# A change to a kernel

A Trainium2 kernel in raw Bass. Each change is traced through the code before it is run; then its result is given, and at the end why.

## The inputs

From the reference program:

~~~python
D_MODEL = 1024
BATCH = 1
SEQ = 256
DEPTH = 1
D_MIX = D_MODEL
D_CONV = D_MIX // 2
CONV_GROUPS = 8
CONV_GROUP_DIM = D_CONV // CONV_GROUPS
CONV_WIDTH = 3
GDN_HEADS = 4
GDN_HEAD_DIM = (D_MIX - D_CONV) // GDN_HEADS
GDN_WIDTH = GDN_HEADS * GDN_HEAD_DIM
GDN_CONV_WIDTH = 4
GDN_CHUNK = 64
D_FF = 2816
NORM_EPS = 1e-6
D_IN_PROJ = 3 * D_CONV + 4 * GDN_WIDTH + 2 * GDN_HEADS
CONV_DIM = 1024
CONV_KERNEL = 31
N_HEADS = 8
QK_NOPE_DIM = 128
QK_ROPE_DIM = 64
V_HEAD_DIM = 128
Q_LORA_RANK = 384
KV_LORA_RANK = 256
ROPE_THETA = 10000.0
Q_BLOCK = 128
D_FF_2 = 4 * D_MODEL
N_BRANCHES = 2
EPS = 1e-6
IN_WIDTHS = (2 * CONV_DIM, Q_LORA_RANK, KV_LORA_RANK, QK_ROPE_DIM, N_BRANCHES * D_MODEL)
IN_DIM = sum(IN_WIDTHS)
IN_SPLIT = tuple(int(v) for v in np.cumsum(IN_WIDTHS)[:-1])
_drawn_inputs = setup_inputs
def setup_inputs(seed=0):
    out = dict(first_inputs(seed))
    for name, value in second_inputs(seed + 1).items():
        if name != "x":
            out[name + "_2"] = value
    return out
def setup_inputs(seed=0):
    import zlib
    import numpy as np
    out = dict(_drawn_inputs(seed))
    spreads = {}
    factors = {'gdn_A_log': 3.783,
     'gdn_dt_bias': 8.0,
     'gdn_out_norm': 3.848,
     'ffn2_norm': 3.378,
     'b_ada_2': 3.886,
     'g_pre_mix_2': 7.503,
     'g_post_mix_2': 8.0,
     'g_pre_mlp_2': 8.0,
     'g_post_mlp_2': 8.0,
     'conv_b_2': 52.902,
     'conv_norm_g_2': 7.974,
     'conv_norm_b_2': 64.0,
     'q_norm_g_2': 8.0,
     'kv_norm_g_2': 8.0}
    for name, (base, spread) in spreads.items():
        noise = np.random.default_rng([zlib.crc32(name.encode()), seed]).standard_normal(out[name].shape)
        drawn = base * np.exp(spread * noise) if base else spread * noise
        out[name] = __import__('jax').numpy.asarray(drawn.astype(out[name].dtype))
    for name, factor in factors.items():
        out[name] = (out[name] * factor).astype(out[name].dtype)
    return out
~~~

## The kernel

This version passes the check below. Parts that the changes do not touch are left out, as marked.

~~~python
from contextlib import ExitStack
import math
import numpy as np
import concourse.bass as bass
from concourse import mybir
F32 = mybir.dt.float32
F32R = mybir.dt.float32r
BF16 = mybir.dt.bfloat16
I32 = mybir.dt.int32
ACT = mybir.ActivationFunctionType
ALU = mybir.AluOpType
AX_X = mybir.AxisListType.X
P = 128
T = 256
D = 1024
KT = D // P
# ... lines 17 to 26 left out
TAPS = 31
PAD = TAPS - 1
NH = 8
NOPE = 128
ROPE = 64
Q_LAT = 384
KV_LAT = 256
D_MLP = 4096
MLP_STEPS = D_MLP // 256
# ... lines 36 to 42 left out
SLOTS = 3
SLAB = 2048
ADA_TILES = 6 * KT
ADA_STEPS = ADA_TILES // 2
ADA_MLP = 4
ADA_EARLY = ADA_STEPS - ADA_MLP
# ... lines 49 to 69 left out
STAGE_ROWS = tuple(_rows)
# ... lines 71 to 120 left out
def slab_plan():
# ... lines 122 to 138 left out
    for k in range(1, MLP_STEPS):
        plan.extend([("mlp_in", k), ("mlp_out", k - 1)])
    plan.append(("mlp_out", MLP_STEPS - 1))
    return plan
SEQUENCES = {
# ... lines 144 to 147 left out
    "head_parts": (("mask", 2), ("q", 6), ("k", 4), ("v", 4)),
    "squares": (("n1_sq", 2), ("n2_sq", 4), ("n3_sq", 4), ("f_sq", 4)),
    "gate_steps": (("ab_abs", 1), ("ab_one", 1), ("g_cum", 1), ("b_low", 1), ("g_low", 1)),
    "gate_curves": (("picks", 1), ("ab_exp", 1), ("ab_ln", 1), ("beta", 2), ("g_high", 1), ("grp_picks", 1)),
    "scale_rows": (("qk_row", 1), ("short_row", 1), ("o_row", 1)),
# ... lines 153 to 162 stand in the diff
    "hidden_silu": (("ffn1_silu", FF_STEPS), ("ffn2_silu", FF_STEPS)),
    "hidden": (("ffn1_h", FF_STEPS), ("ffn2_h", FF_STEPS), ("mlp_sq", MLP_STEPS)),
    "hidden_high": (("ffn1_fh", FF_STEPS), ("ffn2_fh", FF_STEPS), ("mlp_fh", MLP_STEPS)),
    "hidden_low": (("ffn1_fl", FF_STEPS), ("ffn2_fl", FF_STEPS), ("mlp_fl", MLP_STEPS)),
}
# ... lines 168 to 174 left out
SLAB_OF = {entry: s for s, entry in enumerate(PLAN)}
FIRST = {}
for _s, (_phase, _step) in enumerate(PLAN):
    FIRST.setdefault(_phase, _s)
N_SLABS = len(PLAN)
MIX_COL = [1536, 1792, 2048, 2304, 2560, 2816, -1, 512, 768, 1024, 1280, 0, 256, 3072, 3328]
QUERY_BANKS = ((0, 1), (3, 6), (4, 5))
KEY_BANKS, VALUE_BANKS = (7, 0, 1, 3), (6, 7, 0, 1)
# ... lines 183 to 189 stand in the diff
    phase, step = PLAN[s]
    if phase == "mix" and step == MIX_AB:
        return 2
    if phase == "lat" and step == 2:
        return 3
# ... lines 195 to 203 left out
        self.engine, self.semaphore, self.n = engine, semaphore, 0
# ... lines 205 to 207 left out
    def sync(self):
        self.engine.wait_ge(self.semaphore, self.n)
# ... lines 210 to 216 left out
def two_blocks(nc, a):
    with ExitStack() as ctx:
# ... lines 219 to 224 left out
        wh = sb("wh", [P, SLOTS, SLAB], F32R)
        wl = sb("wl", [P, SLOTS, SLAB], F32R)
# ... lines 227 to 229 left out
        vec = sb("vec", [P, 4 * P + STAGE_ROWS[4]])
        ada_raw = sb("ada_raw", [P, KT, 256])
        ada_sum = sb("ada_sum", [P, 256])
        ada = sb("ada", [P, ADA_TILES])
        mods = sb("mods", [P, 4, KT])
# ... lines 235 to 238 left out
        fh = sb("fh", [P, 2, T], F32R)
        fl = sb("fl", [P, 2, T], F32R)
# ... lines 241 to 244 left out
        att_col = sb("att_col", [P, 16])
# ... lines 246 to 256 left out
        ps = [ctx.enter_context(nc.psum_tensor(f"ps{i}", [P, 512], F32)) for i in range(8)]
        def const(name, width, rows=P):
            return con[0:rows, C[name]:C[name] + width]
        ident, ones = const("ident", P), const("ones", P)
# ... lines 261 to 269 left out
        def pair(ap):
            return ap.rearrange("p (m t) -> p m t", m=2)
# ... lines 272 to 315 left out
        w_qn = w2(2048)
        qn = tiles(w_qn, KT)
        w_kn = w2(2048)
        kn = tiles(w_kn, KT)
# ... lines 320 to 322 left out
        w_v = w2(2048)
        v = tiles(w_v, 2)
# ... lines 325 to 329 left out
        lat = tiles(w_v[:, 0:5 * T], 5)
        lat_sq = tiles(w_qr[:, 0:5 * T], 5)
        v_sq = tiles(w_v, KT)
        ln_squares = tiles(w_qr, KT)
        f_squares = tiles(w_qr, KT)
        def scaled_input(t):
# ... lines 336 to 343 stand in the diff
        prob_t = [pt_mem[:, n * 3 * P:(n + 1) * 3 * P] for n in range(2)]
        gate_mem = {"gate_b": tiles(con[:, N_CONST_BOTH:N_CONST_BOTH + KT * T], KT), "gate_a": qn}
        assert used["w1"] <= 17600 and used["w2"] <= 13552, used
        def half_columns(m, i, second):
            return m.rearrange("p (a b s) -> p a b s", b=2, s=2 << i)[:, :, second, :]
# ... lines 349 to 352 left out
        last_high = {"ffn1": yl[:, 4:6, :], "ffn2": xh[:, 0:2, :], "mlp": xh[:, 0:2, :]}
        last_low = {"ffn1": yl[:, 6:8, :], "ffn2": xl[:, 0:2, :], "mlp": xl[:, 0:2, :]}
        named = {}
        def S(name):
            name = SHARED.get(name, (name, 0))[0]
            if name not in named:
                named[name] = sem("s_" + name)
            return named[name]
        def at(name, count):
            return S(name), count + SHARED.get(name, (name, 0))[1]
        slot_loaded = [sem(f"slot{i}_loaded") for i in range(SLOTS)]
        high_done = sem("high_done")
        low_done = sem("low_done")
        taken = sem("taken")
        s_vstep, s_astep, s_pstep = sem("vector_step"), sem("scalar_step"), sem("pool_step")
# ... lines 368 to 376 left out
        def _(sp):
# ... lines 378 to 380 left out
            def free(s):
                if not isinstance(s, int) or s >= SLOTS:
                    sp.wait_ge(low_done, s - SLOTS + 1)
# ... lines 384 to 386 left out
            def deep(s, slot_of, w, step):
                free(s)
                sp.dma_start(slot(slot_of, 2), rows[w][:, bass.ds(step * 2, 2), :]).then_inc(slot_loaded[slot_of % SLOTS], 16)
# ... lines 390 to 450 left out
            for n, c0 in enumerate(MIX_COL):
                s = FIRST["mix"] + n
                if n == MIX_AB:
                    free(s)
                    dst = raw[:, s % SLOTS, 0:KT * P].rearrange("p (k m) -> p k m", k=KT)
# ... lines 456 to 467 left out
            for s in range(FIRST["glu"], FIRST["mlp_in"]):
# ... lines 469 to 481 left out
                elif phase == "uq":
                    free(s)
                    for k in range(3):
                        dst = slot(s, 3)[:, k, :]
                        if n < 2:
                            dst, src = dst.rearrange("p (h c) -> p h c", h=4), uq[:, k, 4 * n:4 * n + 4, 0:NOPE]
                        else:
                            dst, src = dst.rearrange("p (h c) -> p h c", h=NH), uq[:, k, :, NOPE:NOPE + ROPE]
                        sp.dma_start(dst, src).then_inc(slot_loaded[s % SLOTS], 16)
                else:
                    free(s)
                    for k in range(2):
                        dst = slot(s, 2)[:, k, :].rearrange("p (h c) -> p h c", h=NH)
                        sp.dma_start(dst, ukv[:, k, :, n * P:(n + 1) * P]).then_inc(slot_loaded[s % SLOTS], 16)
            s0 = FIRST["mlp_in"]
            wide(s0, s0, "w_mlp_in_2", 0)
            with sp.Fori(0, ADA_MLP) as i:
                for r in range(SLOTS):
                    s = s0 + 1 + 2 * r
                    wide(s + i * 6, s, "w_mlp_in_2", i * 768 + 256 * (r + 1))
                    deep(s + 1 + i * 6, s + 1, "w_mlp_out_2", i * 3 + r)
                modulation(i + ADA_EARLY)
            for k in range(ADA_MLP * SLOTS + 1, MLP_STEPS):
                s = s0 + 2 * k - 1
# ... lines 506 to 512 stand in the diff
            sp.wait_ge(*at("stored", 64))
        @block.gpsimd
        def _(pool):
            ps_ = Steps(pool, s_pstep)
            pool.memset(zero[:, :], 0.0).then_inc(S("zero"), 1)
            pool.memset(qkvp[:, :, 0:3], 0.0).then_inc(S("pads"), 1)
            pool.memset(mpad[:, :, 0:2], 0.0).then_inc(S("pads"), 1)
            def modulation(step):
                flat = ada_raw[:, :, :].rearrange("p k m -> p (k m)")
                pool.wait_ge(*at("ada_loaded", step * 16 + 16))
                pool.tensor_tensor(ada_raw[:, :, :], ada_raw[:, :, :], c_act[:, :].unsqueeze(2).to_broadcast([P, KT, 256]),
                                   ALU.mult).then_inc(S("ada_part"), 1)
                pool.wait_ge(*at("ada_part", step * 3 + 1))
                pool.tensor_tensor(flat[:, 0:1024], flat[:, 0:1024], flat[:, 1024:2048], ALU.add).then_inc(S("ada_part"), 1)
                pool.wait_ge(*at("ada_part", step * 3 + 2))
                pool.tensor_tensor(flat[:, 0:512], flat[:, 0:512], flat[:, 512:1024], ALU.add).then_inc(S("ada_part"), 1)
# ... lines 529 to 531 left out
                pool.tensor_tensor(ada_sum[:, :], flat[:, 0:256], flat[:, 256:512], ALU.add).then_inc(S("ada_free"), 1)
            def squares(n, ready, dst, pairs=range(4)):
# ... lines 534 to 537 left out
            for b in range(4):
                pool.wait_ge(*(at("high_part", b + 1) if b < 3 else (high_done, 1)))
                some = slice(512 * b, 512 * b + 512)
                pool.tensor_tensor(wl[:, 0, some], raw[:, 0, some], wh[:, 0, some].bitcast(F32), ALU.subtract)\
                    .then_inc(S("low_part") if b < 3 else low_done, 1)
            squares("n1", "x_in", sq, (0, 1))
            pool.wait_ge(*at("c_act", 1))
            pool.wait_ge(low_done, 3)
# ... lines 546 to 553 left out
            for k in range(3):
                for t in range(4):
                    dst = cc if k == 0 else g_row
# ... lines 557 to 568 left out
            pool.dma_start(cosines.bitcast(I32), a["positions_2"].to_broadcast([P, T])).then_inc(S("pos_loaded"), 16)
# ... lines 570 to 599 left out
            for g, group in enumerate(POOL_TILES):
# ... lines 601 to 607 left out
                for k in range(1, last + 1):
                    if (g, k) in ACT_TAPS:
                        n = ACT_TAPS.index((g, k))
                        pool.wait_ge(*at("tap_scaled", n + 1))
                        pool.tensor_tensor(sums, sums, tap_mem[n % 3], ALU.add).then_inc(S("tap_added"), 1)
# ... lines 613 to 627 left out
        def _(act):
            st = Steps(act, s_astep)
            def cast(s):
                act.wait_ge(slot_loaded[s % SLOTS], landed(s))
                if s >= SLOTS:
                    act.wait_ge(taken, s - SLOTS + 1)
                n = slab_floats(s)
                act.activation(wh[:, s % SLOTS, 0:n], raw[:, s % SLOTS, 0:n], ACT.Copy).then_inc(high_done, 1)
            def cast_in_loop(s, i, per, count):
                act.wait_ge(slot_loaded[s % SLOTS], i * (16 * count) + landed(s))
                act.wait_ge(taken, i * per + (s - SLOTS + 1))
                act.activation(wh[:, s % SLOTS, :], raw[:, s % SLOTS, :], ACT.Copy).then_inc(high_done, 1)
            def norm_in(n, ready, gain):
                for t in range(KT):
                    if t % 2 == 0:
                        act.wait_ge(*at(ready, t // 2 + 1))
                    act.activation(xh[:, t, :], resid[:, t, :], ACT.Copy, scale=col(gain, t)).then_inc(S(n + "_xh"), 1)
            def high_pair(n, ready, gain, b, high):
                act.wait_ge(*at(ready, b + 1))
                for t in (2 * b, 2 * b + 1):
                    act.activation(high[:, t, :], resid[:, t, :], ACT.Copy, scale=col(gain, t)).then_inc(S(n + "_xh"), 1)
# ... lines 649 to 759 left out
            for u in range(UNITS):
                dst = k_dec[:, u * P:(u + 1) * P] if u < 4 else k_be[:, (u - 4) * P:(u - 3) * P]
                scale = cols[:, 20 + u:21 + u] if u < 4 else cols[:, 28 + u - 4:29 + u - 4]
# ... lines 763 to 768 left out
            for u in range(UNITS):
                act.activation(v_beta[:, u * P:(u + 1) * P], ps[2 + u // 4][:, (u % 4) * P:(u % 4 + 1) * P], ACT.Copy,
                               scale=cols[:, 8 + u:9 + u]).then_inc(S("v_nat"), 1)
# ... lines 772 to 885 left out
            for n in range(3):
# ... lines 887 to 891 left out
                dst = qn[:, 4 * n:4 * n + 4, :] if n < 2 else qr_raw[:, :, :]
# ... lines 893 to 898 left out
            for b, bank in enumerate(KEY_BANKS):
                act.activation(kn[:, 2 * b:2 * b + 2, :], pair(ps[bank][:, :]), ACT.Copy).then_inc(S("k"), 1)
            scale_taps(1)
            act.wait_ge(taken, s + 2)
# ... lines 903 to 905 left out
            def attn_exp(h):
# ... lines 907 to 909 left out
                for qt in range(2):
                    w = (qt + 1) * P
                    o = qt * P
                    act.activation(prob[h % 2][:, o:o + w], ps[h % 2][:, o:o + w], ACT.Exp,
                                   bias=att_col[:, 8 * (h % 2) + 2 + qt:8 * (h % 2) + 3 + qt],
                                   accum_out=att_col[:, 8 * (h % 2) + 4 + qt:8 * (h % 2) + 5 + qt]).then_inc(S("att_exp"), 1)
# ... lines 916 to 924 left out
            def attn_out(h):
                act.wait_ge(*at("att_o", h + 1))
                if h == 0:
                    act.wait_ge(taken, FIRST["ukv"] + 2)
                act.activation(yh[:, h, :], head_out(h), ACT.Copy).then_inc(S("o_yh"), 1)
            cast(s + 4)
            def late_logits(n, bank):
                phase, m = LATE_GATES[n]
                act.wait_ge(taken, SLAB_OF[LATE_GATES[n]] + 1)
                act.activation(gate_mem[phase][:, 2 * m:2 * m + 2, :], pair(bank[:, :]), ACT.Copy).then_inc(S("logits"), 1)
# ... lines 935 to 966 left out
            for b in range(4):
                act.wait_ge(*at("ln_cen", b + 1))
                act.activation(ln_squares[:, 2 * b:2 * b + 2, :], conv[:, 2 * b:2 * b + 2, :], ACT.Square).then_inc(S("ln_sq"), 1)
            root("ln", ps[1][:, 0:T], kr_raw, D)
            act.wait_ge(*at("f_kept", 1))
            act.activation(std[:, :], std[:, :], ACT.Sqrt, scale=1.0 / D, bias=eps).then_inc(S("f_std"), 1)
# ... lines 973 to 987 left out
            for n in range(4):
                s = FIRST["w_out"] + n
                act.wait_ge(taken, s + 1)
                act.activation(v_sq[:, 2 * n:2 * n + 2, :], pair(ps[4 + n % 2][:, :]), ACT.Square).then_inc(S("y_sq"), 1)
# ... lines 992 to 996 left out
            act.wait_ge(*at("y_std", 1))
            act.activation(y_eps, std[:, :], ACT.Square, scale=math.sqrt(D // P * EPS)).then_inc(S("y_eps"), 1)
            for b in range(4):
                act.wait_ge(*at("x3", b + 1))
                act.activation(v_sq[:, 2 * b:2 * b + 2, :], resid[:, 2 * b:2 * b + 2, :], ACT.Square).then_inc(S("x3_sq"), 1)
            act.wait_ge(*at("x3_stat", 1))
            act.activation(scale_m, ps[7][:, 0:T], ACT.Sqrt, scale=1.0 / D).then_inc(S("x3_std"), 1)
            act.activation(z_eps, ps[7][:, 0:T], ACT.Square, scale=math.sqrt(D // P * EPS) / D).then_inc(S("z_eps"), 1)
            act.wait_ge(*at("y_rstd", 1))
            for t in range(KT):
                act.wait_ge(*at("h2_f", t + 1))
                act.activation(xh[:, t, :], qn[:, t, :], ACT.Copy).then_inc(S("h2_xh"), 1)
                if t % 2:
                    half, tk = OUT_ORDER[t // 2]
                    act.wait_ge(*at("x3_turned", t // 2 + 1))
                    act.activation(upad_out[:, tk, half * 512:(half + 1) * 512], ps[t // 2][:, :], ACT.Copy,
                                   scale=inv_y_col[:, tk:tk + 1]).then_inc(S("x3_kept"), 1)
            cast(FIRST["w_out"] + 3 + 3)
            s0 = FIRST["mlp_in"]
            def square(count, high=fh):
                act.wait_ge(*at("mlp_relu", count))
                act.activation(high[:, :, :], pair(hid[:, 0, :]), ACT.Square).then_inc(S("mlp_fh"), 1)
            cast(s0 + 3)
            square(1)
            with act.Fori(0, (MLP_STEPS - 1) // SLOTS - 1) as i:
                for r in range(SLOTS):
                    s = s0 + 1 + 2 * r
                    cast_in_loop(s + 3, i, 6, 2)
                    act.wait_ge(taken, i * 6 + (s + 2))
                    square(i * 3 + (r + 2))
                    cast_in_loop(s + 4, i, 6, 2)
            for k in range(MLP_STEPS - SLOTS, MLP_STEPS):
                s = s0 + 2 * k - 1
                if s + 3 < N_SLABS:
                    cast(s + 3)
                if k < MLP_STEPS - 1:
                    act.wait_ge(taken, s + 2)
                    square(k + 1)
                else:
# ... lines 1036 to 1046 stand in the diff
            def sub(s):
                n = slab_floats(s)
                dve.wait_ge(high_done, s + 1)
                dve.tensor_tensor(wl[:, s % SLOTS, 0:n], raw[:, s % SLOTS, 0:n], wh[:, s % SLOTS, 0:n].bitcast(F32),
                                  ALU.subtract).then_inc(low_done, 1)
            def sub_in_loop(s, i, per):
                dve.wait_ge(high_done, i * per + (s + 1))
                dve.tensor_tensor(wl[:, s % SLOTS, :], raw[:, s % SLOTS, :], wh[:, s % SLOTS, :].bitcast(F32),
                                  ALU.subtract).then_inc(low_done, 1)
            def low_tiles(n, gain, tiles_of, high, low):
                for t in tiles_of:
                    dve.wait_ge(*at(n + "_xh", t + 1))
                    dve.scalar_tensor_tensor(low[:, t, :], resid[:, t, :], col(gain, t), high[:, t, :].bitcast(F32),
# ... lines 1060 to 1065 left out
            def inverse(n, dst, src):
                dve.wait_ge(*at(n + "_std", 1))
                dve.reciprocal(dst, src).then_inc(S(n + "_rstd"), 1)
# ... lines 1069 to 1087 left out
            def ffn(name, n):
                s0 = FIRST[name + "_gate"]
                gate_bank, up_bank = FF_BANKS[name]
                def gate(s, count):
                    dve.wait_ge(taken, s + 1)
                    scaled(pair(hid[:, 0, :]), ps[gate_bank]).then_inc(S(name + "_gate"), 1)
                def up(s, count):
                    dve.wait_ge(taken, s + 1)
                    scaled(pair(hid[:, 2, :]), ps[up_bank]).then_inc(S(name + "_up"), 1)
# ... lines 1097 to 1107 left out
                if name == "ffn1":
# ... lines 1109 to 1111 left out
                    ins.then_inc(S("vec"), 1)
# ... lines 1113 to 1135 left out
                for b in range(4):
                    if b < 3:
                        dve.wait_ge(*at(name + "_bank", b + 1))
                    else:
                        dve.wait_ge(taken, s + 1)
                    dve.scalar_tensor_tensor(resid[:, 2 * b:2 * b + 2, :], pair(ps[b][:, :]), 0.5,
                                             resid[:, 2 * b:2 * b + 2, :], ALU.mult, ALU.add).then_inc(S(name + "_resid"), 1)
# ... lines 1143 to 1149 left out
            dve.tensor_copy(vec[:, 4 * P:], ps[6][:, 0:STAGE_ROWS[4]]).then_inc(S("vec"), 1)
            dve.wait_ge(*at("vec", 1))
            for b in range(4):
# ... lines 1153 to 1156 left out
                dve.tensor_copy(resid[:, 2 * b:2 * b + 2, :], pair(ps[b][:, :])).then_inc(S("x_in"), 1)
            dve.wait_ge(low_done, 1)
# ... lines 1159 to 1172 left out
            def evac(n, dst):
                dve.wait_ge(taken, s0 + n + 1)
                scaled(dst, ps[4 + n % 2]).then_inc(S("mix_evac"), 1)
# ... lines 1176 to 1357 left out
            scale = ps[6][:, T:2 * T]
# ... lines 1359 to 1373 left out
            def convolve(n):
                for _ in range(min(n, len(taps_left))):
                    group, k = taps_left.pop(0)
                    for t in group:
# ... lines 1378 to 1380 left out
                        else:
                            dst = conv_sum(t) if k < TAPS - 1 else conv[:, t, :]
# ... lines 1383 to 1490 left out
            def mix_b(n):
                dve.wait_ge(taken, FIRST["attn_out"] + n + 1)
# ... lines 1493 to 1522 left out
            for n in range(4):
                s = FIRST["conv_out"] + n
                dve.wait_ge(taken, s + 1)
# ... lines 1526 to 1536 left out
            def gained(n, src, gain, done):
                for t in (2 * n, 2 * n + 1):
                    ins = dve.tensor_scalar(qn[:, t, :], src(t), mods[:, gain, t:t + 1], None, ALU.mult)
                ins.then_inc(S(done), 1)
# ... lines 1541 to 1546 left out
            dve.wait_ge(*at("y_std", 1))
            for b in range(4):
# ... lines 1549 to 1551 left out
                dve.tensor_tensor(resid[:, both, :], resid[:, both, :], qn[:, both, :], ALU.add).then_inc(S("x3"), 1)
            dve.wait_ge(*at("y_col", 1))
            dve.reciprocal(inv_y_col, tiles(ps[5][:, 0:2 * P], 2)[:, :, 0]).then_inc(S("y_rstd"), 1)
# ... lines 1555 to 1559 left out
            dve.wait_ge(*at("x3_std", 1))
            for n in range(KT + 1):
                if n < KT:
                    dve.scalar_tensor_tensor(qn[:, n, :], scale_m, ada[:, 24 + n:25 + n], qn[:, n, :], ALU.mult, ALU.add)\
# ... lines 1564 to 1568 left out
                dve.tensor_tensor(xl[:, t, :], qn[:, t, :], xh[:, t, :].bitcast(F32), ALU.subtract).then_inc(S("h2_xl"), 1)
            s0 = FIRST["mlp_in"]
            def relu(s):
                dve.wait_ge(taken, s + 1)
                dve.tensor_scalar(hid[:, 0, :], ps[4][:, :], 0.0, None, ALU.max).then_inc(S("mlp_relu"), 1)
            def rest(count, high=fh, low=fl):
# ... lines 1575 to 1578 left out
                dve.tensor_tensor(low[:, :, :], pair(hid[:, 1, :]), high[:, :, :].bitcast(F32), ALU.subtract)\
                    .then_inc(S("mlp_fl"), 1)
            def last_gate():
                g, r = VECS["b_ada_2"]
                gate = slice(2 * ADA_EARLY, ADA_TILES)
                dve.wait_ge(*at("ada_taken", ADA_STEPS))
# ... lines 1585 to 1592 stand in the diff
            sub(s0 + 3)
            with dve.Fori(0, (MLP_STEPS - 1) // SLOTS - 1) as i:
                for r in range(SLOTS):
                    s = s0 + 1 + 2 * r
                    relu(i * 6 + s)
# ... lines 1598 to 1600 left out
            for k in range(MLP_STEPS - SLOTS, MLP_STEPS):
# ... lines 1602 to 1605 left out
                if k < MLP_STEPS - 1:
                    rest(k + 1)
                else:
                    rest(k + 1, last_high["mlp"], last_low["mlp"])
                if s + 4 < N_SLABS:
# ... lines 1611 to 1627 stand in the diff
                     by_tile=False):
                slab = s if slab is None else slab
                pe.wait_ge(low_done, s + 1)
                n = KT * P * m_tiles
                h, l = (w[:, slab % SLOTS, 0:n].rearrange("p (k m) -> p k m", k=KT) for w in (wh, wl))
                order = [(m, k) for k in inputs for m in range(m_tiles)] if by_tile else \
                    [(m, k) for m in range(m_tiles) for k in inputs]
                for m, k in order:
                    if tile_ready is not None and m == 0:
                        pe.wait_ge(*at(tile_ready, tile_base(k)))
                    for j, (w, r) in enumerate(((h, x), (h, y), (l, x))):
                        mm = pe.matmul(bank[:, m * T:(m + 1) * T], w[:, k, m * P:(m + 1) * P], r[:, k, :],
                                       start=(m == 0 and k == 0 and j == 0), stop=(k == KT - 1 and j == 2),
                                       skip_group_check=True)
                if inputs[-1] == KT - 1:
                    mm.then_inc(taken, 1)
            def half_slab(s, m, bank):
                pe.wait_ge(low_done, s + 1)
                h, l = (w[:, s % SLOTS, :].rearrange("p (k m) -> p k m", k=KT) for w in (wh, wl))
                for k in range(KT):
                    for j, (w, r) in enumerate(((h, xh), (h, xl), (l, xh))):
                        mm = pe.matmul(bank[:, m * T:(m + 1) * T], w[:, k, m * P:(m + 1) * P], r[:, k, :],
                                       start=(m == 0 and k == 0 and j == 0), stop=(k == KT - 1 and j == 2),
                                       skip_group_check=True)
                if m:
                    mm.then_inc(taken, 1)
            def first_slab(bank):
                h, l = (w[:, 0, :].rearrange("p (k m) -> p k m", k=KT) for w in (wh, wl))
                for b in range(4):
                    if b in (1, 2):
                        turn_input(b + 1)
                    for k in (2 * b, 2 * b + 1):
                        pe.wait_ge(*at("n1_xl", k + 1))
                        for m in range(2):
                            for j, r in enumerate((xh, xl)):
                                pe.matmul(bank[:, m * T:(m + 1) * T], h[:, k, m * P:(m + 1) * P], r[:, k, :],
                                          start=(m == 0 and k == 0 and j == 0), stop=False, skip_group_check=True)
                    pe.wait_ge(*(at("low_part", b + 1) if b < 3 else (low_done, 1)))
                    for k in (2 * b, 2 * b + 1):
                        for m in range(2):
                            mm = pe.matmul(bank[:, m * T:(m + 1) * T], l[:, k, m * P:(m + 1) * P], xh[:, k, :],
                                           start=False, stop=(k == KT - 1), skip_group_check=True)
                mm.then_inc(taken, 1)
            def deep(s, slab=None):
                slab = s if slab is None else slab
                pe.wait_ge(low_done, s + 1)
                h, l = (w[:, slab % SLOTS, :].rearrange("p (k m) -> p k m", k=2) for w in (wh, wl))
                for k in range(2):
                    for m in range(KT):
# ... lines 1677 to 1682 stand in the diff
                    pe.matmul(ps[b][:, :], zero[0:1, 0:P], zero[0:1, :], start=True, stop=True, skip_group_check=True)
            def column_sums(n, src, k_tiles, out, ready, signal=True, by_pair=False):
                pe.wait_ge(*at(*ready))
                for k in range(k_tiles):
                    if by_pair and k % 2 == 0 and k:
                        pe.wait_ge(*at(ready[0], ready[1] + k // 2))
                    mm = pe.matmul(out, ones, src(k), start=(k == 0), stop=(k == k_tiles - 1), skip_group_check=True)
                if signal:
                    mm.then_inc(S(n + "_stat"), 1)
            def keep_busy(count, bank):
                for _ in range(count):
                    pe.matmul(ps[bank][:, 0:T], ones, con[:, C["levels"]:C["levels"] + T], start=True, stop=True,
                              skip_group_check=True)
            def one(k):
                return k + 1
            def modulate(step):
                pe.wait_ge(*at("ada_free", step + 1))
                for m in range(2):
                    mm = pe.matmul(ps[7][:, bass.ds(step * 2 + m, 1)], ada_sum[:, m * P:(m + 1) * P], ones[:, 0:1], start=True,
                                   stop=True, skip_group_check=True)
# ... lines 1703 to 1710 left out
            def ffn(name, n, high, low, prev_free):
# ... lines 1712 to 1752 left out
                pe.wait_ge(low_done, s + 1)
# ... lines 1754 to 1761 left out
                mm.then_inc(taken, 1)
# ... lines 1763 to 1795 left out
            def row_sums(n, name, tile_of, count, bank, ready):
                pe.wait_ge(*at(*ready))
                sel = const(name, 8 * count).rearrange("p (t r) -> p t r", r=8)
                for t in range(count):
                    mm = pe.matmul(bank[0:8, 0:T], sel[:, t, :], sq[:, tile_of + t, :], start=(t == 0), stop=(t == count - 1),
                                   skip_group_check=True)
# ... lines 1802 to 1891 left out
            for h in range(HEADS):
                mm = pe.matmul(unit(ps[1], h), unit(k_be, h), unit(tt_mat, HEADS + h), start=(h == 0), stop=True,
                               skip_group_check=True)
# ... lines 1895 to 1905 left out
            for h in range(HEADS):
                pe.matmul(unit(ps[1], h), unit(tt_mat, HEADS + h), unit(v_beta, HEADS + h), start=(h == 0), stop=False,
                          skip_group_check=True)
# ... lines 1909 to 1912 left out
            for h in range(HEADS):
                pe.matmul(unit(ps[2], h), unit(state, h), q_n[:, h, CH:2 * CH], start=(h == 0), stop=False, skip_group_check=True)
                mm = pe.matmul(unit(ps[2], h), unit(v_new, HEADS + h), unit(at_mat, HEADS + h), start=False, stop=True,
                               skip_group_check=True)
# ... lines 1917 to 1966 left out
            for n in range(3):
# ... lines 1968 to 1972 left out
                for m in range(4):
                    for k in range(3):
                        if n == 0 and m == 0:
                            pe.wait_ge(*at("lat_yl", k + 1))
                        for j, (w, r) in enumerate(((h, yh), (h, yl), (l, yh))):
                            mm = pe.matmul(ps[QUERY_BANKS[n][m // 2]][:, (m % 2) * T:(m % 2 + 1) * T], w[:, k, m * P:(m + 1) * P],
                                           r[:, k, :], start=(m % 2 == 0 and k == 0 and j == 0), stop=(k == 2 and j == 2),
                                           skip_group_check=True)
# ... lines 1981 to 1987 left out
            for m in range(NH):
                for k in range(2):
                    for j, (w, r) in enumerate(((h, yh), (h, yl), (l, yh))):
                        mm = pe.matmul(ps[KEY_BANKS[m // 2]][:, (m % 2) * T:(m % 2 + 1) * T], w[:, k, m * P:(m + 1) * P],
                                       r[:, 3 + k, :], start=(m % 2 == 0 and k == 0 and j == 0), stop=(k == 1 and j == 2),
                                       skip_group_check=True)
            mm.then_inc(taken, 1)
            pe.wait_ge(*at("q", 6))
            for b in range(2):
                pe.matmul(pair(ps[4 + b][:, :]), swap, qr_raw[:, 2 * b:2 * b + 2, :], start=True, stop=True).then_inc(S("q_swap"), 1)
            pe.wait_ge(low_done, s + 2)
            h, l = (w[:, (s + 1) % SLOTS, :].rearrange("p (k m) -> p k m", k=2) for w in (wh, wl))
            for b, bank in enumerate(VALUE_BANKS):
                tk, half = b // 2, b % 2
# ... lines 2002 to 2007 left out
            mm.then_inc(taken, 1)
# ... lines 2009 to 2029 left out
            def weigh(h):
# ... lines 2031 to 2034 left out
                pe.matmul(bank[:, 0:T], v[:, 0, h * P:(h + 1) * P], prob_t[h % 2][:, 0:T], start=True, stop=False,
                          skip_group_check=True)
                pe.matmul(bank[:, P:T], v[:, 1, h * P:(h + 1) * P], prob_t[h % 2][:, T:T + P], start=False, stop=True,
                          skip_group_check=True).then_inc(S("att_o"), 1)
# ... lines 2039 to 2071 left out
            def norm_sums(n):
                if n == 1:
                    pe.wait_ge(*at("conv_done", 1))
                    pe.wait_ge(*at("att_exp", 2 * NH))
                    for k in range(KT):
                        mm = pe.matmul(ps[0][:, 0:T], ones, conv[:, k, :], start=(k == 0), stop=(k == KT - 1),
                                       skip_group_check=True)
# ... lines 2079 to 2083 left out
            def y_sums(n):
                for b in ((), (0,), (1,), (2, 3))[n]:
                    pe.wait_ge(*at("y_sq", b + 1))
                    for k in (2 * b, 2 * b + 1):
                        mm = pe.matmul(ps[6][:, 0:T], ones, v_sq[:, k, :], start=(k == 0), stop=(k == KT - 1),
                                       skip_group_check=True)
                if n == 3:
                    mm.then_inc(S("y_stat"), 1)
            pe.wait_ge(*at("ln_rstd", 1))
# ... lines 2093 to 2095 left out
            pe.wait_ge(*at("y_std", 1))
# ... lines 2097 to 2101 left out
            def x3_sums(b):
                pe.wait_ge(*at("x3_sq", b + 1))
                for k in (2 * b, 2 * b + 1):
                    mm = pe.matmul(ps[7][:, 0:T], ones, v_sq[:, k, :], start=False, stop=(k == KT - 1), skip_group_check=True)
                if b == 3:
                    mm.then_inc(S("x3_stat"), 1)
            def turn_x3(n):
                half, tk = OUT_ORDER[n]
                pe.wait_ge(*at("x3", 2 * half + 2))
                for t in range(4 * half, 4 * half + 4):
                    mm = pe.transpose(ps[n][:, (t % 4) * P:(t % 4 + 1) * P], resid[:, t, tk * P:(tk + 1) * P], ident)
# ... lines 2113 to 2122 left out
            pe.wait_ge(*at("x3_kept", 4))
            clear_sums()
            with pe.Fori(0, ADA_MLP) as i:
                for r in range(SLOTS):
                    s = s0 + 1 + 2 * r
# ... lines 2128 to 2167 stand in the diff
        "g_post_mlp_2", "w_in_2", "conv_w_2", "conv_b_2", "conv_norm_g_2", "conv_norm_b_2", "w_conv_out_2",
        "q_norm_g_2", "w_uq_2", "kv_norm_g_2", "w_ukv_2", "w_attn_out_2", "w_out_2", "w_mlp_in_2", "w_mlp_out_2"]
def kernel(**inputs):
    import concourse.bacc as bacc
    from concourse.bass_utils import run_bass_kernel_spmd
# ... lines 2173 to 2177 left out
    aps["out"] = nc.dram_tensor("out", (1, T, D), F32, kind="ExternalOutput").ap()
    two_blocks(nc, aps)
    return run_bass_kernel_spmd(nc, [arrays], core_ids=[0]).results[0]["out"]
~~~

## The check

Each version is built for the chip and then run in the instruction-level simulator with its race detector on. The run must end, and the outputs must be finite and agree with the reference within bounds. A version can fail by a data race, a semaphore race, a deadlock, NaN or inf, wrong values, a read of memory that it has not written, or a refusal by the build. The simulator fills memory that was never written with NaN and refuses most reads of bytes that still belong to an earlier tile.

## Change 1, to the kernel above

~~~diff
--- before.py
+++ after.py
@@ -153,10 +153,13 @@
     "ffn_banks": (("ffn1_bank", 3), ("ffn2_bank", 3)),
     "sums": (("n1_stat", 1), ("n2_stat", 1), ("qk_stat", 1), ("short_stat", 1), ("o_stat", 1), ("n3_stat", 1),
              ("g_stat", 1), ("f_stat", 1), ("lat_stat", 1), ("ln_stat", 1), ("y_stat", 1), ("x3_stat", 1), ("z_stat", 1)),
+    "row_banks": (("gate_row", 2), ("z_bank", 4)),
+    "row_reads": (("gate_kept", 2), ("z_sq", 4)),
+    "row_steps": (("gate_ready", 1), ("z_total", 2)),
     "roots": (("n1_std", 1), ("n2_std", 1), ("qk_std", 1), ("short_std", 1), ("o_std", 1), ("n3_std", 1),
-              ("g_std", 1), ("lat_std", 2), ("ln_std", 1), ("f_std", 1), ("y_std", 1), ("x3_std", 1), ("z_std", 1)),
+              ("g_std", 1), ("lat_std", 2), ("ln_std", 1), ("f_std", 1), ("y_std", 1), ("x3_std", 1), ("z_std", 2)),
     "inverses": (("n1_rstd", 1), ("n2_rstd", 1), ("qk_rstd", 1), ("short_rstd", 1), ("o_rstd", 1), ("n3_rstd", 1),
-                 ("g_rstd", 1), ("ln_rstd", 1), ("f_rstd", 1), ("y_rstd", 1), ("z_rstd", 1)),
+                 ("g_rstd", 1), ("ln_rstd", 1), ("f_rstd", 1), ("y_rstd", 1), ("z_rstd", 2)),
     "resid_ready": (("x_in", 4), ("ffn1_resid", 4), ("mix_resid", 4), ("ffn2_resid", 4), ("x3", 4)),
     "hidden_gate": (("ffn1_gate", FF_STEPS), ("ffn2_gate", FF_STEPS), ("mlp_relu", MLP_STEPS)),
     "hidden_up": (("ffn1_up", FF_STEPS), ("ffn2_up", FF_STEPS)),
@@ -183,7 +186,6 @@
 CONV_BANK = 2
 MIX_AB = 6
 MIX_OUT_BANKS = (5, 4, 2, 3)
-TURN_BANKS = (4, 5, 7, 0)
 OUT_ORDER = ((0, 0), (0, 1), (1, 0), (1, 1))
 FF_BANKS = {"ffn1": (4, 5), "ffn2": (5, 4)}
 def slab_dmas(s):
@@ -336,8 +338,10 @@
             return ps[t % 4][:, t // 4 * T:(t // 4 + 1) * T]
         final_sq, final_coef = att_col[:, 0:KT], att_col[:, KT:2 * KT]
         root_y_col, root_z_col, inv_y_col, inv_z_col = (att_col[:, 2 * n:2 * n + 2] for n in range(4))
+        z_sum, z_tot = att_col[:, 8:12], att_col[:, 12:14]
         table_touch = att_col[:, 15:16]
         y_eps, z_eps, scale_m = kr, kr_raw, ps[6][:, T:2 * T]
+        gate_row, z_rows, z_junk = w_qn[:, 0:D], w_kn, w_v
         upad_out = w_qr.rearrange("p (a n) -> p a n", a=2)
         ident_r, mask_r = fh[:, 0, 0:P], fl[:, 0, 0:P]
         prob = [hid[:, 2 + n, 0:3 * P] for n in range(2)]
@@ -506,7 +510,8 @@
                 wide(s, s, "w_mlp_in_2", 256 * k)
                 deep(s + 1, s + 1, "w_mlp_out_2", k - 1)
             deep(N_SLABS - 1, N_SLABS - 1, "w_mlp_out_2", MLP_STEPS - 1)
-            for n, (half, tk) in enumerate(OUT_ORDER):
+            for n in range(4):
+                tk, half = n // 2, n % 2
                 sp.wait_ge(*at("out_ready", n + 1))
                 sp.dma_start(out_rows[:, tk, half * 512:(half + 1) * 512], upad_out[:, tk, half * 512:(half + 1) * 512])\
                     .then_inc(S("stored"), 16)
@@ -1036,11 +1041,17 @@
                     square(k + 1, last_high["mlp"])
                 if s + 4 < N_SLABS:
                     cast(s + 4)
+            for half in range(2):
+                act.wait_ge(*at("gate_row", half + 1))
+                act.activation(gate_row[:, half * 512:(half + 1) * 512], ps[5 + half][:, :], ACT.Copy).then_inc(S("gate_kept"), 1)
             for n in range(4):
                 act.wait_ge(*at("z_bank", n + 1))
-                act.activation(v_sq[:, 2 * n:2 * n + 2, :], pair(ps[n][:, :]), ACT.Square).then_inc(S("z_sq"), 1)
-            act.wait_ge(*at("z_stat", 1))
-            act.activation(root_z_col, ps[6][:, 0:2], ACT.Sqrt, scale=1.0 / D).then_inc(S("z_std"), 1)
+                act.activation(z_junk[:, n * 512:(n + 1) * 512], ps[n][:, :], ACT.Square, accum_out=z_sum[:, n:n + 1])\
+                    .then_inc(S("z_sq"), 1)
+                if n % 2:
+                    tk = n // 2
+                    act.wait_ge(*at("z_total", tk + 1))
+                    act.activation(root_z_col[:, tk:tk + 1], z_tot[:, tk:tk + 1], ACT.Sqrt, scale=1.0 / D).then_inc(S("z_std"), 1)
         @block.vector
         def _(dve):
             st = Steps(dve, s_vstep)
@@ -1585,8 +1596,8 @@
                 st(dve.tensor_tensor(ada[:, gate], ps[7][:, gate], vec[:, g * P + r + 2 * ADA_EARLY:g * P + r + ADA_TILES], ALU.add))
                 st.sync()
                 g, r = VECS["g_post_mlp_2"]
-                st(dve.tensor_tensor(mods[:, 3, :], ada[:, gate], vec[:, g * P + r:g * P + r + KT], ALU.mult))
-                st.sync()
+                dve.tensor_tensor(mods[:, 3, :], ada[:, gate], vec[:, g * P + r:g * P + r + KT], ALU.mult)\
+                    .then_inc(S("gate_ready"), 1)
             relu(s0)
             sub(s0 + 2)
             rest(1)
@@ -1611,17 +1622,35 @@
                     sub(s + 4)
                 if k == MLP_STEPS - 2:
                     last_gate()
-            for n in range(4):
-                dve.wait_ge(*at("z_sq", n + 1))
-                gained(n, lambda t: ps[t // 2][:, (t % 2) * T:(t % 2 + 1) * T], 3, "z_gained")
-            dve.wait_ge(*at("z_std", 1))
-            dve.reciprocal(inv_z_col, root_z_col).then_inc(S("z_rstd"), 1)
-            dve.wait_ge(*at("z_rstd", 1))
-            for n, (half, tk) in enumerate(OUT_ORDER):
-                dve.wait_ge(*at("turned", n + 1))
+            def gate_rows(n):
+                dve.wait_ge(*at("gate_kept", n % 2 + 1))
+                dve.wait_ge(*at("z_bank", n + 1))
+                st(dve.tensor_tensor(z_rows[:, n * 512:(n + 1) * 512], ps[n][:, :], gate_row[:, n % 2 * 512:(n % 2 + 1) * 512],
+                                     ALU.mult))
+            def row_scale(tk):
+                dve.wait_ge(*at("z_sq", 2 * tk + 2))
+                dve.wait_ge(*at("z_stat", 1))
+                dve.scalar_tensor_tensor(z_tot[:, tk:tk + 1], z_sum[:, 2 * tk:2 * tk + 1], z_sum[:, 2 * tk + 1:2 * tk + 2],
+                                         ps[7][:, T + tk:T + tk + 1], ALU.add, ALU.add).then_inc(S("z_total"), 1)
+                dve.wait_ge(*at("z_std", tk + 1))
+                dve.reciprocal(inv_z_col[:, tk:tk + 1], root_z_col[:, tk:tk + 1]).then_inc(S("z_rstd"), 1)
+                dve.wait_ge(*at("z_rstd", tk + 1))
+            def out_rows_of(n):
+                tk, half = n // 2, n % 2
+                st.sync()
                 dst = upad_out[:, tk, half * 512:(half + 1) * 512]
-                dve.scalar_tensor_tensor(dst, ps[TURN_BANKS[n]][:, :], inv_z_col[:, tk:tk + 1], dst, ALU.mult, ALU.add)\
+                dve.scalar_tensor_tensor(dst, z_rows[:, n * 512:(n + 1) * 512], inv_z_col[:, tk:tk + 1], dst, ALU.mult, ALU.add)\
                     .then_inc(S("out_ready"), 1)
+            gate_rows(0)
+            gate_rows(1)
+            row_scale(0)
+            out_rows_of(0)
+            gate_rows(2)
+            out_rows_of(1)
+            gate_rows(3)
+            row_scale(1)
+            out_rows_of(2)
+            out_rows_of(3)
         @block.tensor
         def _(pe):
             def wide(s, bank, x, y, tile_ready=None, tile_base=0, slab=None, m_tiles=2, inputs=range(KT),
@@ -1677,6 +1706,19 @@
                         for w, r in ((h, fh), (h, fl), (l, fh)):
                             mm = pe.matmul(ps[m // 2][:, (m % 2) * T:(m % 2 + 1) * T], w[:, k, m * P:(m + 1) * P], r[:, k, :],
                                            start=False, stop=False, skip_group_check=True)
+                mm.then_inc(taken, 1)
+            def row_products(n, h, l, k, high, low, stop=False):
+                tk, half = n // 2, n % 2
+                for w, r in ((h, high), (h, low), (l, high)):
+                    mm = pe.matmul(ps[n][:, :], r[:, k, tk * P:(tk + 1) * P], w[:, k, half * 512:(half + 1) * 512],
+                                   start=False, stop=stop, skip_group_check=True)
+                return mm
+            def deep_rows(s, slab):
+                pe.wait_ge(low_done, s + 1)
+                h, l = (w[:, slab % SLOTS, :].rearrange("p (k m) -> p k m", k=2) for w in (wh, wl))
+                for k in range(2):
+                    for n in range(4):
+                        mm = row_products(n, h, l, k, fh, fl)
                 mm.then_inc(taken, 1)
             def clear_sums():
                 for b in range(4):
@@ -2128,40 +2170,33 @@
                     pe.wait_ge(*at("mlp_relu", i * 3 + (r + 1)))
                     wide(i * 6 + s, ps[4], xh, xl, slab=s)
                     pe.wait_ge(*at("mlp_fl", i * 3 + (r + 1)))
-                    deep(i * 6 + (s + 1), slab=s + 1)
+                    deep_rows(i * 6 + (s + 1), slab=s + 1)
                 modulate(i + ADA_EARLY)
             for k in range(ADA_MLP * SLOTS + 1, MLP_STEPS):
                 s = s0 + 2 * k - 1
                 pe.wait_ge(*at("mlp_relu", k))
                 wide(s, ps[4], xh, xl)
+                if k == MLP_STEPS - 1:
+                    pe.wait_ge(*at("gate_ready", 1))
+                    for t in range(KT):
+                        mm = pe.matmul(ps[5 + t // 4][:, (t % 4) * P:(t % 4 + 1) * P], mods[:, 3, t:t + 1].to_broadcast([P, P]), ident,
+                                       start=(t % 4 == 0), stop=True, skip_group_check=True)
+                        if t % 4 == 3:
+                            mm.then_inc(S("gate_row"), 1)
+                    pe.wait_ge(*at("z_eps", 1))
+                    for tk in range(2):
+                        mm = pe.matmul(ps[7][:, T + tk:T + tk + 1], z_eps[:, tk * P:(tk + 1) * P], ones[:, 0:1], start=(tk == 0),
+                                       stop=True, skip_group_check=True)
+                    mm.then_inc(S("z_stat"), 1)
                 pe.wait_ge(*at("mlp_fl", k))
-                deep(s + 1)
+                deep_rows(s + 1, slab=s + 1)
             pe.wait_ge(*at("mlp_fl", MLP_STEPS))
             pe.wait_ge(low_done, N_SLABS)
             h, l = (w[:, (N_SLABS - 1) % SLOTS, :].rearrange("p (k m) -> p k m", k=2) for w in (wh, wl))
-            for m in range(KT):
+            for n in range(4):
                 for k in range(2):
-                    for w, r in ((h, last_high["mlp"]), (h, last_low["mlp"]), (l, last_high["mlp"])):
-                        mm = pe.matmul(ps[m // 2][:, (m % 2) * T:(m % 2 + 1) * T], w[:, k, m * P:(m + 1) * P], r[:, k, :],
-                                       start=False, stop=False, skip_group_check=True)
-                if m % 2:
-                    mm.then_inc(S("z_bank"), 1)
-            pe.wait_ge(*at("z_eps", 1))
-            for tk in range(2):
-                pe.matmul(ps[6][:, tk:tk + 1], z_eps[:, tk * P:(tk + 1) * P], ones[:, 0:1], start=(tk == 0), stop=False,
-                          skip_group_check=True)
-            for k in range(KT):
-                if k % 2 == 0:
-                    pe.wait_ge(*at("z_sq", k // 2 + 1))
-                for tk in range(2):
-                    mm = pe.matmul(ps[6][:, tk:tk + 1], v_sq[:, k, tk * P:(tk + 1) * P], ones[:, 0:1], start=False,
-                                   stop=(k == KT - 1), skip_group_check=True)
-            mm.then_inc(S("z_stat"), 1)
-            for n, (half, tk) in enumerate(OUT_ORDER):
-                for t in range(4 * half, 4 * half + 4):
-                    pe.wait_ge(*at("z_gained", t // 2 + 1))
-                    mm = pe.transpose(ps[TURN_BANKS[n]][:, (t % 4) * P:(t % 4 + 1) * P], qn[:, t, tk * P:(tk + 1) * P], ident)
-                mm.then_inc(S("turned"), 1)
+                    mm = row_products(n, h, l, k, last_high["mlp"], last_low["mlp"], stop=(k == 1))
+                mm.then_inc(S("z_bank"), 1)
 _INS = ["x", "ffn1_norm", "ffn1_w_in", "ffn1_w_out", "mix_norm", "w_mix_in", "conv_short_w", "conv_out_norm",
         "gdn_conv_w", "gdn_A_log", "gdn_dt_bias", "gdn_out_norm", "w_mix_out", "ffn2_norm", "ffn2_w_in", "ffn2_w_out",
         "final_norm", "c_2", "positions_2", "w_ada_2", "b_ada_2", "g_pre_mix_2", "g_post_mix_2", "g_pre_mlp_2",
~~~

### Trace

1. Hunks in order.
- SEQUENCES: adds `row_banks` (gate_row 2, z_bank 4), `row_reads` (gate_kept 2, z_sq 4) and `row_steps` (gate_ready 1, z_total 2); z_std and z_rstd grow to 2.
- `TURN_BANKS` goes.
- New aliases: `z_sum` = att_col 8:12, `z_tot` = 12:14, `gate_row` = w_qn[0:1024], `z_rows` = w_kn, `z_junk` = w_v.
- Sync: the stores go in n order, tk=n//2, half=n%2.
- Scalar: copies ps[5], ps[6] to gate_row, squares ps[0..3] with `accum_out`, takes a root per token tile.
- Vector: `last_gate` signals gate_ready; `gate_rows`, `row_scale`, `out_rows_of` replace gained and turned.
- Tensor: `row_products`/`deep_rows` swap the operands; gate broadcast into ps[5], ps[6]; epsilon sums into ps[7][T:T+2]; last slab by rows.

2. Swapped matmul. `r[:, k, tk*P:(tk+1)*P]` is stationary, [128, 128]; `w[:, k, half*512:(half+1)*512]` is moving, [128, 512]. A slab is 2 x 1024, so half 1 ends at 1024. The output is 512 fp32, one 2 KiB bank. n=0 is tokens 0-127, features 0-511; n=3 is tokens 128-255, features 512-1023. `clear_sums` gives banks 0..3 zeros over all 512 columns with start=True, and every later product has start=False, so it adds. Each slab raises `taken` once. The contraction is right.

3. Last slabs. Are fh and fl overwritten too early? At k=14 (s=s0+27) Scalar waits `taken, s+2` = s0+29, which needs slab s0+28, `deep_rows` of the preceding hidden step, before `square(15)`. The final square goes to xh[:, 0:2] and waits for mlp_relu 16, which comes after `wide(s0+29)`. Both reuses are held by `taken` or relu.

4. Can gate_ready deadlock? The Tensor engine waits for it at k=15, after `wide(s0+29)`. Vector reaches `last_gate` in trip k=14, after `rest(15)` and the subtraction of slab s0+31. These need square(15), which needs slab s0+28, and cast s0+31, which needs taken s0+29; both precede the wait. ada_taken is raised by the finished loop's modulations. Lines 1602-1605 are left out; the printed dependencies form no cycle.

5. Gate broadcast. The stationary is `mods[:, 3, t:t+1]` repeated over 128 columns and the moving operand is ident, so each output row holds feature t*128+n's gate. Bank 5 takes t=0..3, bank 6 t=4..7. Start at t=0 and t=4 clears the bank's bits, and the other three overwrite fresh columns. Earlier readers of ps[5] (y_rstd) and ps[6] (scale_m, through h2_f) precede x3_kept 4, which the Tensor engine awaited. Mods is complete, as gate_ready is attached to its write.

6. ps[7]. The Vector add reading its gate columns is followed by `st.sync()` before gate_ready. Only afterwards do the epsilon matmuls write columns 256 and 257. The start at tk=0 clears bits, not data; tk=1 overwrites. Vector waits for z_stat before reading. One PSUM tensor input and an SBUF pointer scalar make the add legal.

7. Shared counts. The Tensor engine raises gate_row 2, then z_bank 4; Scalar raises gate_kept 2, then z_sq 4; Vector raises gate_ready 1, then z_total 2. z_std 1 and 2 come from Scalar, z_rstd 1 and 2 from Vector. Each group has one issuer in listed order. Lines 144-147 are left out, so a second listing of z_bank or z_sq cannot be looked for.

8. SBUF aliases. v_sq, in w_v, was last read by x3_sums on the Tensor engine; z_bank is later. qn was last read for h2_xl, before mlp work; gate_row is later. kn belongs to attention and the gated mix after it, before mlp work. z_junk ends at 2048. The att_col ranges 2:4, 4:6, 6:8, 8:12, 12:14 and column 15 are disjoint.

9. Tail handshake. Vector does gate_rows 0 and 1, then row_scale(0) waits for z_sq 2; Scalar squares 0 and 1, then waits for z_total 1. Vector raises it, Scalar takes the root, Vector the reciprocal. For tk=1, z_sq 4 then z_total 2, the same way. `st.sync()` covers z_rows before out_rows_of, and z_rstd covers the inverse. The epsilon joins the sum once per token, and the stores match out_ready order. The arithmetic closes.

10. Removed waits. The old Vector loop had `dve.wait_ge(*at("z_sq", n + 1))` before reading bank n, so Scalar's read of that bank was over. The old squares did not feed that multiplication; the wait separated two readers. What separates them now? Scalar: `act.wait_ge(*at("z_bank", n + 1))`, then Square of `ps[n]`. Vector: `gate_kept, n % 2 + 1` and `z_bank, n + 1`, then multiply from `ps[n]`. The gate_kept copies come before all four squares on Scalar, so they say nothing about the square.

11. n=0: z_bank 1 arrives, gate_kept is long up, and both engines start on ps[0], all 128 partitions and 512 columns. n=1: Vector reads ps[1] without z_sq 2, which it awaits only in row_scale(0). n=2: z_sq 2 is known, but square 2 is not ordered against gate_rows(2). n=3 likewise. The Trainium skill's PSUM page says two engines on one bank and quadrant at once raise PSUM_COLLISION, Scalar-read with Vector-read included, and that the readers mostly get wrong data.

12. Weighing. Layout, counts, initialisation and handshakes close. The unordered Scalar and Vector reads of ps[0] come first, and no line closes them. The remaining doubt is whether the detector counts two reads of one bank as a conflict. The forecast is a PSUM bank conflict in the final evacuation.

Verdict before the run: it fails with a data race (chance of passing: 40 in 100).

### Result

The version failed with a data race.

~~~text
PsumBankConflict: PSUM bank conflict (core 0): Activation READ(ps0) and the earlier DVE READ(ps0) both use PSUM bank 0, partitions 0-31, and nothing orders them: the earlier instruction is DVE instruction #781 and engine Activation is only synchronized with DVE instructions through #780.
Prior Instruction I-3086 : DVE TensorTensor wait:S[s_row_banks]>=3 out=[dt.float32@work2_set+6384:[[13552, 128], [1, 512]]] in=[dt.float32@ps0_set:[[512, 128], [1, 512]], dt.float32@work2_set+4336:[[13552, 128], [1, 512]]] op=AluOpType.mult  update:S[vector_step]++1
Current Instruction I-1835 : ACT Activation wait:S[s_row_banks]>=3 out=[dt.float32@work2_set+10480:[[13552, 128], [1, 512]], dt.float32@att_col_set+8:[[16, 128], [1, 1]]] in=[dt.float32@ps0_set:[[512, 128], [1, 512]], 0, 1, 0] func=ActivationFunctionType.Square  update:S[s_row_reads]++1
~~~

## Trying a fix

Steps 10 and 11 found this: DVE #781, I-3086, multiplies from ps0 at `s_row_banks>=3`, which is z_bank 1; Activation I-1835 squares ps0 at that same count. Scalar is synchronized only through #780. A multiply has to wait for its bank's z_sq.

~~~diff
--- before.py
+++ after.py
@@ -1625,5 +1625,5 @@
             def gate_rows(n):
                 dve.wait_ge(*at("gate_kept", n % 2 + 1))
-                dve.wait_ge(*at("z_bank", n + 1))
+                dve.wait_ge(*at("z_sq", n + 1))
                 st(dve.tensor_tensor(z_rows[:, n * 512:(n + 1) * 512], ps[n][:, :], gate_row[:, n % 2 * 512:(n % 2 + 1) * 512],
                                      ALU.mult))
~~~

Each square now ends before Vector reads the same bank, and z_sq follows z_bank, so the products are still complete. No cycle forms: squares 0 and 1 precede Scalar's wait for z_total 1, and squares 2 and 3 need only that total, raised before `gate_rows(2)`. Semaphore totals stay. The remaining risk is a second fault hidden behind this one, such as an SBUF alias in a left-out line or a wrong value. Chance of passing: 86 in 100.

The patched version passed the check.

The pass confirms that the `z_sq` wait clears the reported conflict in this check; the patched version was not run on a chip. The patch cures the fault; the Square and the multiply of one bank no longer overlap. The forecast says squares 2 and 3 "need only that total"; false: each also waits for `act.wait_ge(*at("z_bank", n + 1))`, which the Tensor engine raises without waiting for any of Vector's `gate_rows` multiplies, so still no cycle forms.

## Why change 1 failed

Two engines may not use one PSUM bank and quadrant together, reads included; the rule comes from the message and the Trainium skill's PSUM page. Before the change, `dve.wait_ge(*at("z_sq", n + 1))` kept the two reads apart. The page measured Scalar-read with Vector-read raising `PSUM_COLLISION` and mostly returning wrong data, so on a chip the kernel would be exposed to both whenever the reads overlap. This kernel on a chip is not run.

The trace in hindsight. The forecast of a data race was right. Steps 10 and 11 decided it, and they hold. The result settles step 12's doubt: the detector does count two unordered reads of one bank by different engines as a conflict. For `z_bank`, the doubt in step 7 about lines 144-147 is answered by the printed waits, which agree with its count. Step 2 says that each slab raises `taken` once; that is false for the last slab, which raises `z_bank` four times instead, and no printed line waits for its `taken`. Step 4's unseen lines 1602-1605 played no part in the finding. The patched version passed, so no second fault hid behind this one in the check.

To carry over. When a change removes or replaces a wait between two engines that use PSUM, check whether it also kept their accesses to one bank and quadrant apart, reads against reads included, even where no data passes between them.
